# A change to a kernel

A Trainium2 kernel in Tile. Each change is traced through the code before it is run; then its result is given, and at the end why.

## The inputs

From the reference program:

~~~python
D_MODEL = 1024
BATCH = 1
SEQ = 512
DEPTH = 1
HG_HEADS = 4
HG_DK = 128
HG_DV = 128
HG_WIDTH = HG_HEADS * HG_DK
HG_CHUNK = 64
DA_HEADS = 4
DA_HEAD = 64
DA_VDIM = 2 * DA_HEAD
DA_QK_WIDTH = DA_HEADS * 2 * DA_HEAD
DA_WIDTH = DA_HEADS * DA_VDIM
Q_BLOCK = 128
ROPE_THETA = 10000.0
N_GROUPS = 4
EXPERTS_PER_GROUP = 8
N_EXPERTS = N_GROUPS * EXPERTS_PER_GROUP
TOP_K = 2
D_FF_EXPERT = 512
MOE_BLOCK = 128
EPS = 1e-6
IN_COLS = 4 * HG_WIDTH + 2 * DA_QK_WIDTH + DA_WIDTH + 2 * D_MODEL
N_MEM = 256
RMS_EPS = 1e-6
RW_HEADS = 8
RW_HEAD_DIM = 64
RW_WIDTH = RW_HEADS * RW_HEAD_DIM
RW_DECAY_LORA = 64
RW_AAA_LORA = 64
RW_GATE_LORA = 128
RW_GN_EPS = 64e-5
DSA_HEADS = 8
DSA_HEAD_DIM = 64
DSA_WIDTH = DSA_HEADS * DSA_HEAD_DIM
DSA_KV_RANK = 128
IDX_HEADS = 4
IDX_DIM = 64
IDX_TOPK_MAX = 256
X_HEADS = 4
X_HEAD_DIM = 256
X_WIDTH = X_HEADS * X_HEAD_DIM
N_EXPERTS_2 = N_GROUPS * EXPERTS_PER_GROUP
TOP_K_INNER = 2
D_EXPERT = 512
MOE_BLOCK_2 = 256
RW_COLS = sum(RW_SIZES)
def setup_inputs(seed=0):
    out = dict(first_inputs(seed))
    for name, value in second_inputs(seed + 1).items():
        if name != "x":
            out[name + "_2"] = value
    return out
def setup_inputs(seed=0):
    import zlib
    import numpy as np
    out = dict(_drawn_inputs(seed))
    spreads = {}
    factors = {'rw_w2_2': 5.525,
     'rw_a0_2': 3.102,
     'rw_k_k_2': 4.039,
     'rw_k_a_2': 3.235,
     'rw_ln_w_2': 3.67,
     'rw_ln_b_2': 5.35,
     'kv_norm_2': 5.374,
     'b_gate_2': 8.0,
     'norm_cross_2': 6.153,
     'norm_mem_2': 7.185,
     'b_router_g_2': 50.6,
     'b_router_e_2': 31.152,
     'norm_final_2': 7.755,
     'norm_ffn_2': 8.0}
    for name, (base, spread) in spreads.items():
        noise = np.random.default_rng([zlib.crc32(name.encode()), seed]).standard_normal(out[name].shape)
        drawn = base * np.exp(spread * noise) if base else spread * noise
        out[name] = jnp.asarray(drawn.astype(out[name].dtype))
    for name, factor in factors.items():
        out[name] = (out[name] * factor).astype(out[name].dtype)
    return out
~~~

## The kernel

This version passes the check below. Parts that the changes do not touch are left out, as marked.

~~~python
from contextlib import ExitStack
import itertools
import math
import numpy as np
import concourse.bass as bass
import concourse.tile as tile
from concourse import mybir
import concourse._compat as _compat
def _quiet(msg, *args, **kwargs):
    pass
_compat.warn_once_per_call_stack = _quiet
_compat.log.warn_once_per_call_stack = _quiet
# ... lines 13 to 26 left out
D = 1024
# ... lines 28 to 55 left out
        self.parts, self.at, self.n = [], {}, 0
    def add(self, name, a):
        self.at[name] = (self.n, a.shape[1])
# ... lines 59 to 62 left out
def prep(inp):
    g = {k: np.asarray(v) for k, v in inp.items()}
    A = {}
    A["x"] = np.ascontiguousarray(g["x"].reshape(4, 128, D))
# ... lines 67 to 89 left out
    ck = np.concatenate([w[:, 2688:2756], np.zeros((D, 60), np.float32), w[:, 2304:2432]], axis=1)
# ... lines 91 to 109 left out
    A["mem"] = np.ascontiguousarray(g["mem_2"].reshape(2, 128, D))
# ... lines 111 to 140 left out
class Net:
    def __init__(self, tc, ins, out, at, dump=None):
        self.tc, self.nc, self.I, self.out, self.at = tc, tc.nc, ins, out, at
        self.dump = dump or {}
        self.es = ExitStack()
        self.pinned, self.late, self.moe_pool = False, None, None
        self.todo, self.ready, self.cur, self.rest, self.bufs = [], [], [], [], {}
# ... lines 148 to 151 left out
    def split(self, hi, lo, src, scale=None, lo_eng=None):
# ... lines 153 to 159 left out
    def pin(self, i):
        if self.pinned:
            self.tc.keep_in_program_order(i)
    def mm(self, *a, **k):
        self.pin(self.nc.tensor.matmul(*a, **k))
# ... lines 165 to 169 left out
    def persistent(self):
        tc, nc, es = self.tc, self.nc, self.es
        self.P = es.enter_context(tc.tile_pool(name="persist", bufs=1))
        self.ps = es.enter_context(tc.tile_pool(name="ps", bufs=1, space=PSUM))
        P = self.P
        self.acc = P.tile([128, 4, D], F32, name="acc")
# ... lines 176 to 198 left out
        return self.ps.tile(list(shape), dt, name="ps_" + tag, tag=tag, bufs=bufs)
    def banks(self, *tags):
        self.bset, self.nbank = tags, -1
    def _norm_tile(self, x, out, wk, junk):
# ... lines 203 to 205 left out
        nc.scalar.activation(ss[:, 1:2], ss[:, 0:1], AF.Sqrt, scale=1.0 / D, bias=self.eps)
# ... lines 207 to 213 left out
    def half_square(self, t, i, junk, vector=False):
        self._square(vector, junk, self.acc[:, t, i * 512:(i + 1) * 512], self.nq[:, i, t:t + 1])
    def sqrt_table(self):
        self.tc.keep_in_program_order(self.nc.scalar.activation(self.nq[:, 2, 0:1], self.eps, AF.Sqrt))
    def row_scale(self):
        nc, nq = self.nc, self.nq
        with self.tc.high_priority():
            nc.vector.tensor_add(nq[:, 2, :], nq[:, 0, :], nq[:, 1, :])
            nc.scalar.activation(nq[:, 2, :], nq[:, 2, :], AF.Sqrt, scale=1.0 / D, bias=self.eps)
            nc.vector.reciprocal(self.r, nq[:, 2, :])
    def _norm4(self, outs):
        with self.tc.high_priority():
            for t in range(4):
                r = self.r[:, t:t + 1]
                if t == 1:
                    self.nc.scalar.activation(outs[t], self.acc[:, t, :], AF.Copy, scale=r)
                else:
                    self.nc.vector.tensor_scalar(outs[t], self.acc[:, t, :], r, None, op0=ALU.mult)
    def _norm_tp(self, xs, gain, hi, lo):
# ... lines 233 to 238 left out
        for k, b in enumerate(banks):
            nc.scalar.activation(hi[:, k, :w], b[:, :w], AF.Copy, scale=gain[:, k:k + 1])
            nc.vector.scalar_tensor_tensor(lo[:, k, :w], b[:, :w], gain[:, k:k + 1], hi[:, k, :w].bitcast(F32),
                                           op0=ALU.mult, op1=ALU.subtract)
    def tok_sums(self, b, sq, c, ind):
        g = ind.shape[1]
        for t in range(4):
            self.nc.tensor.matmul(b[:, t, c:c + g], sq[:, t * 128:(t + 1) * 128], ind, start=True, stop=True)
# ... lines 247 to 258 left out
    def wslot(self, src, pool, tag="wslot", n=None):
        k = src.shape[1] // 512
        t = pool.tile([128, k, 512], F32, name="wslot", tag=tag, bufs=self.bufs.get((pool, tag)))
# ... lines 262 to 270 left out
    def ahead(self, n):
        while self.todo and len(self.ready) < n:
            pool, tag = next(self.where)
            pool = {"late": self.late, "moe": self.moe_pool}.get(pool, pool)
            src, c = self.todo.pop(0)
            self.ready.append(self.wslot(src, pool, tag, c))
# ... lines 277 to 325 left out
    def dense1(self, rings, late):
        tc, nc, I = self.tc, self.nc, self.I
# ... lines 328 to 332 left out
        self.plan(halves(I["wd1"], 0, 27), [], [(es.enter_context(tc.tile_pool(name="ring1", bufs=2)), "wslot")])
# ... lines 334 to 338 left out
        xin = big("C", (128, 4, D))
# ... lines 340 to 352 left out
        with tc.high_priority():
            for t in range(4):
                self._norm_tile(xin[:, t, :], xin[:, t, :], wk, junk=self.acc[:, t, :])
        self._norm_tp([xin[:, t, :] for t in range(4)], col("norm_mix"), hT[0], hT[1])
        raw = self.acc
# ... lines 358 to 361 left out
        mn = big("D", (128, 2, D))
# ... lines 363 to 377 left out
        for k in range(8):
# ... lines 379 to 381 left out
            nc.scalar.activation(mT[:, k, :], b, AF.Copy, scale=self.nmem[:, k:k + 1])
# ... lines 383 to 419 left out
        for t in range(4):
            sq = k4([128, 1024])
            nc.gpsimd.tensor_mul(sq, raw[:, t, :], raw[:, t, :])
            nc.vector.reduce_sum(ss[:, t], sq.rearrange("p (i h d) -> p i h d", i=2, h=8), axis=AX.X)
        nc.scalar.activation(ss, ss, AF.Sqrt, scale=1.0 / 64, bias=self.eps)
# ... lines 425 to 445 left out
        def scales(r):
            nc.scalar.activation(r, r, AF.Sqrt, scale=1.0 / 128, bias=self.eps)
            nc.vector.reciprocal(r, r)
        rd = A.tile([128, 4, 8], F32, name="onr", bufs=2)
        for h in range(4):
            vh = dv[:, :, h * 128:(h + 1) * 128]
            aT = B.tile([128, 4, 512], F32, name="aT", bufs=2)
            for i in range(4):
# ... lines 454 to 459 left out
                for m, b in enumerate(sb):
# ... lines 461 to 464 left out
                    nc.scalar.activation(pe[:, :n], b[:, :n], AF.Exp, scale=0.125, bias=st[:, 2 + m:3 + m],
# ... lines 466 to 479 left out
            sq = k4([128, 512])
            nc.scalar.activation(sq, b, AF.Square)
            b = self.bank("a", (128, 4, 2))
            self.tok_sums(b, sq, 0, one2)
# ... lines 484 to 493 left out
        th = big("D")
        dense(8, hT, "T", lambda j, b: nc.scalar.activation(th[:, j, :], b, AF.Tanh, scale=0.5))
# ... lines 496 to 510 left out
        av = self.acc.rearrange("p t n -> p (t n)")
# ... lines 512 to 515 left out
        for h in range(4):
# ... lines 517 to 525 left out
            nc.scalar.activation(dr, dr, AF.Exp, scale=-1.0)
            nc.gpsimd.tensor_mul(krel[:, h, :], kk[:, h, :], dr)
            nc.scalar.activation(de, de, AF.Exp, scale=-1.0)
# ... lines 529 to 540 left out
        for m in range(4):
# ... lines 542 to 577 left out
            sq = k2([128, 4, 128])
            nc.scalar.activation(sq, bo, AF.Square)
            b = self.bank("a", (128, 8))
            for h in range(4):
                nc.tensor.matmul(b[:, 2 * h:2 * h + 2], sq[:, h, :], one2, start=True, stop=True)
# ... lines 583 to 586 left out
        def gate(i):
            gt[i] = big("gt%d" % i)
            dense(8, hT, "T", lambda j, b: nc.scalar.activation(gt[i][:, j, :], b, AF.Tanh, scale=0.5))
        for i in range(4):
            gate(i)
        yh = [big("D", dt=F32R), big("E", dt=F32R)]
        og = B.tile([128, 4, 512], F32, name="aT", bufs=2)
        def ev_og(j, b):
            s = og[:, j, :]
            nc.scalar.activation(s, b, AF.Tanh, scale=0.5)
# ... lines 597 to 611 left out
        for i in range(2):
            def ev_hg(j, b, i=i):
# ... lines 614 to 617 left out
                nc.scalar.activation(mx[0][:, c, :], t, AF.Copy, scale=0.5)
# ... lines 619 to 621 left out
        for t in range(4):
            nc.scalar.dma_start(self.acc[:, t, :], I["x"][t])
# ... lines 624 to 626 left out
        late()
        m32 = self.late.tile([128, 8, 256], F32, name="m32", tag="xg")
        nc.scalar.dma_start(m32, self.memd)
        self.mem = [self.late.tile([128, 2, 4, 256], F32R, name="ms", tag="wslot", bufs=3) for _ in range(2)]
        for i in range(2):
            def ev_o(j, b, i=i):
                a = self.acc[:, j, i * 512:(i + 1) * 512]
# ... lines 634 to 657 left out
    def keys_values(self):
        nc = self.nc
        self.kvd = self.dram.tile([2, 2, 128, 4, 256], F32, name="kvd")
        t = self.late.tile([128, 4, 512], F32R, name="kvo", tag="xg")
# ... lines 662 to 689 left out
    def route_half(self, i, tmp, fill=None):
# ... lines 691 to 695 left out
        if i:
            xl = self.late.tile([128, 4, 512], F32, name="xl", tag="xg")
# ... lines 698 to 705 left out
        for t in range(4):
# ... lines 707 to 709 left out
            for k in range(4):
                c = i * 512 + k * 128
                self.pin(nc.tensor.transpose(b[:, k * 128:(k + 1) * 128], self.acc[:, t, c:c + 128], self.c("ident")))
# ... lines 713 to 725 left out
        for t in range(4):
            self._square(0 if i else t, tmp([128, 512]), self.acc[:, t, i * 512:(i + 1) * 512], self.rs[:, t, i:i + 1])
        rs = self.rs
        if i:
            for t in range(4):
                nc.scalar.activation(rs[:, t, 3:4], rs[:, t, 1:2], AF.Sqrt, scale=1.0 / D, bias=rs[:, t, 2:3])
# ... lines 732 to 734 left out
        else:
            nc.scalar.activation(rs[:, 0, 3:4], rs[:, 0, 0:1], AF.Sqrt)
            nc.vector.tensor_scalar(rs[:, :, 2], rs[:, :, 0], 1.0 / D, 1e-6, op0=ALU.mult, op1=ALU.add)
# ... lines 738 to 740 left out
    def moe(self, W, ring, after=None):
        tc, nc = self.tc, self.nc
        es = ExitStack()
        L = es.enter_context(tc.tile_pool(name="moe", bufs=1))
        self.moe_pool = es.enter_context(tc.tile_pool(name="ringm", bufs=NM))
        acc, cm, br, rs, lps, gain = self.acc, self.cm, self.br, self.rs, self.lps, self.gain
# ... lines 747 to 753 left out
        xgs = lambda: self.late.tile([128, 8, 256], F32, name="xg", tag="xg")
        yys = lambda: self.late.tile([128, 2, D], F32R, name="yy", tag="yy", bufs=1)
# ... lines 756 to 760 left out
        xs = [L.tile([128, 4, D], F32R, name="xs%d" % i) for i in range(2)]
        for t in range(4):
            r = rs[:, t, 4:5]
            if t < 2:
                nc.scalar.activation(xs[0][:, t, :], acc[:, t, :], AF.Copy, scale=r)
                nc.vector.scalar_tensor_tensor(xs[1][:, t, :], acc[:, t, :], r, xs[0][:, t, :].bitcast(F32),
                                               op0=ALU.mult, op1=ALU.subtract)
            else:
                x = L.tile([128, D], F32, name="xn", tag="oh")
                nc.scalar.activation(x, acc[:, t, :], AF.Copy, scale=r)
# ... lines 771 to 797 left out
        M = L.tile([128, 4, 2, 32], F32, name="M", tag="s1")
# ... lines 799 to 812 left out
        mt = L.tile([128, 4, 2, 32], F32, name="mt", tag="hidT")
# ... lines 814 to 821 left out
        key = L.tile([128, 4, 2], F32, name="key")
        nc.vector.scalar_tensor_tensor(key, mf[:, :, 0:2], 64.0, rk[:, 0], op0=ALU.mult, op1=ALU.add)
        nc.vector.scalar_tensor_tensor(key, rk[:, 1], 1984.0, key, op0=ALU.mult, op1=ALU.add)
# ... lines 825 to 827 left out
        gm = L.tile([128, 4, 32, 2], F32R, name="gm")
        def weights():
            g2 = L.tile([128, 4, 4], F32, name="ge2")
            nc.vector.tensor_tensor(g2, lg[:, :, 0:4], mv[:, 0, :, 0:1].broadcast_to([128, 4, 4]), op=ALU.subtract)
            nc.scalar.activation(g2, g2, AF.Exp)
            gw = L.tile([128, 8, 4], F32, name="gw")
            nc.vector.reduce_sum(gw[:, 0, :], g2, axis=AX.X)
            nc.vector.reciprocal(gw[:, 1, :], gw[:, 0, :])
            nc.vector.tensor_sub(gw[:, 2, :], mv[:, 1, :, 1], mv[:, 1, :, 0])
            nc.scalar.activation(gw[:, 3, :], gw[:, 2, :], AF.Exp)
            nc.vector.tensor_scalar(gw[:, 4, :], gw[:, 3, :], 1.0, None, op0=ALU.add)
            nc.vector.reciprocal(gw[:, 5, :], gw[:, 4, :])
            nc.vector.tensor_mul(G[:, :, 0], gw[:, 1, :], gw[:, 5, :])
            nc.vector.tensor_mul(G[:, :, 1], G[:, :, 0], gw[:, 3, :])
            nc.vector.tensor_tensor(mt, M, G[:, :, :, None].broadcast_to([128, 4, 2, 32]), op=ALU.mult)
            nc.vector.tensor_add(M[:, :, 0, :], mt[:, :, 0, :], mt[:, :, 1, :])
            self.split(gm[:, :, :, 0], gm[:, :, :, 1], M[:, :, 0, :])
        def gather(oh, n, xg, ks=range(8)):
            for k in ks:
                b = self.bank("a")
                for t in range(4):
                    for i in range(2):
                        self.mm(b[:, :n], xs[i][:, t, k * 128:(k + 1) * 128], oh[:, t, :n],
                                start=(t == 0 and i == 0), stop=(t == 3 and i == 1))
                nc.scalar.activation(xg[:, k, :n], b[:, :n], AF.Copy, scale=gain[:, k:k + 1])
        def scat(sid):
            S = L.tile([128, 512], F32R, name="S")
            nc.vector.tensor_scalar(S, krow[:, 0, :], sid, None, op0=ALU.is_equal)
            nc.vector.scalar_tensor_tensor(S, krow[:, 1, :], sid, S.bitcast(F32), op0=ALU.is_equal, op1=ALU.add)
            return S
        def up(xg, c0, ws, last=False):
            m = 128 // len(ws)
            hb = []
            for j in range(2):
                b = self.bank("d%d" % j)
                for k in range(8):
                    if last and k % 4 == 0 and (j or k):
                        self.warm("d2", 50, self.oneb)
                    for e, w in enumerate(ws):
                        r = slice(e * m, e * m + m)
                        self.mm(b[r, :], xg[:, k, c0 + e * m:c0 + e * m + m], w(2 * j + k // 4)[:, k % 4, :],
                                start=(k == 0), stop=(k == 7))
                hb.append(b)
            s1 = L.tile([128, 512], F32, name="s1")
            nc.scalar.activation(s1, hb[0], AF.Silu)
            nc.vector.tensor_mul(s1, hb[1], s1)
            return s1
        def turned(s1):
            b = self.bank("d2", (128, 4, 128))
            for f in range(4):
                self.pin(nc.tensor.transpose(b[:, f, :], s1[:, f * 128:(f + 1) * 128], ident))
            hT = L.tile([128, 4, 128], F32, name="hidT")
            nc.scalar.activation(hT, b, AF.Copy)
            return hT
        def runs(last):
            x = (0, 512, 768, 1024) if last else (0, 512, 1024)
            return [slice(*x) for x in zip(x, x[1:])]
        def down(hT, ws, gcol, last=False):
            m = 128 // len(ws)
            yy = yys()
            y = [yy[:, i, :] for i in range(2)]
            for c in runs(last):
                b = self.bank("a")[:, :c.stop - c.start]
                for f in range(4):
                    for e, w in enumerate(ws):
                        r = slice(e * m, e * m + m)
                        self.mm(b[r, :], hT[:, f, r], w(4 + c.start // 512)[:, f, c.start % 512:c.start % 512 + b.shape[1]],
                                start=(f == 0), stop=(f == 3))
                nc.scalar.activation(y[0][:, c], b, AF.Copy, scale=gcol)
                nc.vector.scalar_tensor_tensor(y[1][:, c], b, gcol, y[0][:, c].bitcast(F32),
                                               op0=ALU.mult, op1=ALU.subtract)
            return y
        def scatter(S, y, done=lambda t, c: None, last=False):
            for c in runs(last):
                for t in range(4):
                    b = self.bank("a")[:, :c.stop - c.start]
                    for i in range(2):
                        self.mm(b, S[:, t * 128:(t + 1) * 128], y[i][:, c], start=(i == 0), stop=(i == 1))
                    nc.vector.tensor_add(acc[:, t, c], acc[:, t, c], b)
                    done(t, c)
# ... lines 908 to 914 stand in the diff
            n = nc.values_load(exi[0:1, 16:17], min_val=0, max_val=15)
            with tc.For_i(0, n):
                e = nc.values_load(exi[0:1, 0:1], min_val=0, max_val=31)
                io = L.tile([128, 128], F32, name="x_io", tag="s1")
                nc.vector.memset(io, -1.0)
                nc.vector.tensor_scalar(io[:, 0:64], iota[:, 0:64], xt[:, 1, 0:1], None, op0=ALU.add)
                nc.vector.tensor_add(sid[0:64], pidx[0:64], xt[0:64, 1, 0:1])
                oh = L.tile([128, 4, 256], F32R, name="oh")
                og = L.tile([128, 2, 128], F32, name="x_og", tag="hidT")
                bg = self.bank("d2", (128, 2))
                for t in range(4):
                    nc.vector.tensor_scalar(oh[:, t, 0:128], io, key[:, t, 0:1], None, op0=ALU.is_equal)
                    nc.vector.scalar_tensor_tensor(oh[:, t, 0:128], io, key[:, t, 1:2], oh[:, t, 0:128].bitcast(F32),
                                                   op0=ALU.is_equal, op1=ALU.add)
                    for j in range(2):
                        nc.vector.tensor_scalar(og[:, j, :], io, key[:, t, j:j + 1], G[:, t, j:j + 1],
                                                op0=ALU.is_equal, op1=ALU.mult)
                    nc.vector.tensor_add(og[:, 0, :], og[:, 0, :], og[:, 1, :])
                    nc.tensor.matmul(bg, og[:, 0, :], onec, start=(t == 0), stop=(t == 3))
                gc = L.tile([128, 1], F32, name="gc", bufs=4)
                nc.vector.tensor_copy(gc, bg[:, 0:1])
                xg = xgs()
                gather(oh, 128, xg)
                ws = {}
                def w(i):
                    if i not in ws:
                        ws[i] = self.wslot(W[e, i], ring)
                    return ws[i]
                y = down(turned(up(xg, 0, [w])), [w], gc)
# ... lines 944 to 949 stand in the diff
                nc.vector.tensor_copy(xt[:, 0, 0:15], xt[:, 3, 0:15])
                nc.vector.tensor_copy(exi[:, 0:15], xt[:, 3, 0:15])
        krow = L.tile([128, 2, 512], F32, name="krow", tag="krow")
        gcs = []
        def blocks():
            ex = L.tile([128, 4, 32], F32, name="ex")
            e7 = L.tile([128, 32, 16], F32, name="e7", tag="oh")
            nc.vector.tensor_tensor(e7[:, :, 0:7], cnt[:, :, None].broadcast_to([128, 32, 7]),
                                    m64[:, None, :].broadcast_to([128, 32, 7]), op=ALU.is_gt)
            nc.vector.reduce_sum(ex[:, 0, :], e7[:, :, 0:7], axis=AX.X)
            nc.vector.memset(ex[:, 1, :], 1.0)
            nc.vector.tensor_tensor_scan(ex[:, 2, :], ex[:, 1, :], ex[:, 0, :], 0.0, op0=ALU.mult, op1=ALU.add)
            xt = L.tile([128, 4, 16], F32, name="xt")
            i16 = iota[:, 0:16]
            e8 = e7.rearrange("p e i -> p (e i)").rearrange("p (i e) -> p i e", e=32)
            nc.vector.tensor_tensor(e8, i16[:, :, None].broadcast_to([128, 16, 32]),
                                    ex[:, 2, None, :].broadcast_to([128, 16, 32]), op=ALU.is_ge)
            nc.vector.reduce_sum(xt[:, 0, :], e8, axis=AX.X)
            nc.vector.tensor_tensor(e8, e8, ex[:, 0, None, :].broadcast_to([128, 16, 32]), op=ALU.mult)
            nc.vector.reduce_sum(xt[:, 1, :], e8, axis=AX.X)
            nc.vector.tensor_sub(xt[:, 1, :], i16, xt[:, 1, :])
            nc.vector.tensor_scalar(xt[:, 1, :], xt[:, 1, :], 2048.0, 2048.0, op0=ALU.mult, op1=ALU.add)
            nc.vector.scalar_tensor_tensor(xt[:, 1, :], xt[:, 0, :], 64.0, xt[:, 1, :], op0=ALU.mult, op1=ALU.add)
            nc.vector.tensor_scalar(xt[:, 0, :], xt[:, 0, :], 31.0, None, op0=ALU.min)
            exi = L.tile([128, 17], I32, name="exi")
            nc.vector.tensor_copy(exi[:, 0:16], xt[:, 0, :])
            nc.vector.tensor_copy(exi[:, 16:17], ex[:, 2, 31:32])
# ... lines 977 to 983 stand in the diff
                nc.vector.scalar_tensor_tensor(oh[:, t, :], iota[:, 0:256], kq[:, t, 1:2], oh[:, t, :].bitcast(F32),
                                               op0=ALU.is_equal, op1=ALU.add)
            return oh
        def gates(oh):
            b = self.bank("a", (128, 2, 2, 2))
            for q in range(2):
                for t in range(4):
                    e = 2 * (len(gcs) + q)
                    self.mm(b[:, q].rearrange("p e i -> p (e i)"), oh[:, t, q * 128:q * 128 + 128],
                            gm[:, t, e:e + 2, :].rearrange("p e i -> p (e i)"), start=(t == 0), stop=(t == 3))
            gc = L.tile([128, 2], F32, name="gc", bufs=4)
            for e in range(2):
                r = slice(e * 64, e * 64 + 64)
                nc.vector.reduce_sum(gc[r], b[r, :, e, :], axis=AX.X)
            gcs.extend([gc[:, 0:1], gc[:, 1:2]])
        oh, xgb, steps = onehot(0), [xgs()], iter(())
        self.filled(32)
        self.banks("a0", "a1", "a2", "a3", "d3")
        gather(oh, 256, xgb[0])
        self.pinned = True
        for p in range(16):
            q, last = p // 2, p == 15
            ws = {}
            def half(e):
                def w(i):
                    while (i, e) not in ws:
                        n = len(ws)
                        ws[n // 2, n % 2] = self.next()
                    return ws[i, e]
                return w
            hs = [half(0), half(1)]
            s1 = up(xgb[q], (p % 2) * 128, hs, last)
            units = []
            if p == 0:
                weights()
                for j in range(2):
                    b = self.bank("a")
                    for t in range(4):
                        self.pin(nc.tensor.transpose(b[:, t * 128:(t + 1) * 128],
                                                     key[:, t, j:j + 1].to_broadcast([128, 128]), ident))
                    nc.scalar.activation(krow[:, j, :], b, AF.Copy)
                gates(oh)
                oh = onehot(2)
            elif p < 14:
                if p % 2 == 0 or p == 1:
                    gates(oh)
                    xgb.append(xgs())
                units = range(8) if p == 1 else range(4 * (p % 2), 4 * (p % 2) + 4)
            gather(oh, 256, xgb[-1], units)
            if not units:
                for _ in range(4):
                    next(steps, None)
            hT = turned(s1)
            for _ in steps:
                pass
            sid = L.tile([128, 1], F32, name="sid", bufs=2)
            nc.vector.tensor_scalar(sid, pidx, 128.0 * p, None, op0=ALU.add)
            S = scat(sid)
            if last:
                self.sqrt_table()
            y = down(hT, hs, gcs[p], last)
            def done(t, c):
# ... lines 1046 to 1051 stand in the diff
                xt, exi = blocks()
            if p % 2 and p < 13:
                oh = onehot(p + 3)
        for _ in steps:
            pass
        if not after:
# ... lines 1058 to 1063 stand in the diff
        a = [W[2 * p + e, i] for p in range(16) for i in range(6) for e in range(2)]
        return a[:-2] + [(x, 256) for x in a[-2:]]
    def dense2(self):
        tc, nc, I = self.tc, self.nc, self.I
        es = ExitStack()
        A = es.enter_context(tc.tile_pool(name="d2a", bufs=1))
        wk = es.enter_context(tc.tile_pool(name="d2w", bufs=1))
        self.plan(halves(I["wd2"], 0, 27), [], [(es.enter_context(tc.tile_pool(name="ring2", bufs=2)), "wslot")])
        k2 = lambda shape, dt=F32: wk.tile(shape, dt, name="k2", bufs=4)
        k3 = lambda shape, dt=F32: wk.tile(shape, dt, name="k3", bufs=3)
        big = lambda tag, shape=(128, 4, 512), dt=F32: A.tile(list(shape), dt, name=tag, tag=tag)
        dense = lambda nk, act, mode, evac, pre="d", pool=(): self.dense(nk, act, mode, evac, wk, split_bufs=3, pre=pre, pool=pool)
        ident = self.c("ident")
        n = sum(v[1] for v in self.at["cols2"].values())
        cols = A.tile([128, n], F32, name="cols2")
        nc.scalar.dma_start(cols, I["cols2"])
        col = lambda nm: self.col(cols, "cols2", nm)
        X4 = big("X4", (128, 2048))
        bd64, mgram = A.tile([128, 128], F32, name="bd64"), X4[:, 1856:1984]
        nc.scalar.dma_start(bd64, self.col(I["consts2"], "consts2", "bd64"))
        nc.scalar.dma_start(mgram, self.col(I["consts2"], "consts2", "mgram"))
        hT = [big("hT%d" % i, (128, 8, 512), F32R) for i in range(2)]
        self.pinned = True
        self.warm("d1", 90, self.oneb)
        self.pinned = False
        xn = big("X2", (128, 4, D))
        self._norm4([xn[:, t, :] for t in range(4)])
        self._norm_tp([xn[:, t, :] for t in range(4)], col("norm_mix_2"), hT[0], hT[1])
        xd = self.dram.tile([128, 4, D], F32, name="xd")
        nc.scalar.dma_start(xd, self.acc)
        lora = big("lora", (128, 512))
        nc.scalar.dma_start(lora, I["lora"])
        kvn = X4[:, 1600:1728]
        r2 = I["rows2"]
        nc.gpsimd.dma_start(kvn, bass.AP(tensor=r2.tensor, offset=r2.offset, ap=[[0, 128], [1, 128]]))
        cc = X4[:, 1984:2030]
        omu, hw0, ha0, oka, hbg, hka = cc[:, 0:14], cc[:, 14:18], cc[:, 18:22], cc[:, 22:26], cc[:, 26:42], cc[:, 42:46]
        nc.vector.tensor_scalar(omu, col("shift_mu_2"), -1.0, 1.0, op0=ALU.mult, op1=ALU.add)
        nc.vector.tensor_scalar(hw0, col("rw_w0_2"), 0.5, None, op0=ALU.mult)
        nc.vector.tensor_scalar(ha0, col("rw_a0_2"), 0.5, None, op0=ALU.mult)
        nc.vector.tensor_scalar(hka, col("rw_k_a_2"), 0.5, None, op0=ALU.mult)
        nc.vector.tensor_scalar(oka, hka, -1.0, 1.0, op0=ALU.mult, op1=ALU.add)
        nc.vector.tensor_scalar(hbg, col("b_gate_2"), 0.5, None, op0=ALU.mult)
        mu = col("shift_mu_2")
        def shifted(dst, b, j):
            nc.scalar.activation(dst, b, AF.Copy, scale=omu[:, j:j + 1])
            nc.vector.scalar_tensor_tensor(dst[:, 1:512], b[:, 0:511], mu[:, j:j + 1], dst[:, 1:512],
                                           op0=ALU.mult, op1=ALU.add)
        D1 = big("pT", (128, 2048))
        qix = D1[:, 0:1024].rearrange("p (h t) -> p h t", h=2)
        kix = D1[:, 1024:1536]
        ckw = D1[:, 1536:2048].rearrange("p (t n) -> p t n", t=4)
        xw = big("xw", (128, 512))
        xg = A.tile([128, 512], F32, name="xg")
        def ev_misc(j, b):
            if j < 2:
                shifted((xw, xg)[j], b, 12 + j)
            else:
                nc.scalar.activation(qix[:, j - 2, :], b, AF.Copy)
        dense(8, hT, "T", ev_misc)
        rr, kr, vr = big("r"), big("k"), big("v")
        dense(8, hT, "T", lambda j, b: shifted(kr[:, j, :], b, 4 + j))
        AR = self.acc.rearrange("p t n -> p (t n)").rearrange("p (q c s n) -> p q c s n", q=4, c=8, s=2)
        BK = big("X2", (128, 4, 8, 2, 64))
        v4 = lambda t: t.rearrange("p (c t) -> p c t", t=64)
        v5 = lambda t: t.rearrange("p (m u t) -> p m u t", u=2, t=64)
        B3 = BK.rearrange("p q (m u) s n -> p q m (u s) n", u=2)
        kx, bx = B3[:, :, :, 0:4:3, :], B3[:, :, :, 1:3, :]
        hs = A.tile([128, 4, 8], F32, name="hs")
        pair = bd64[:, 0:128:64]
        bn = self.bank("a", (128, 4, 8))
        for p in range(4):
            sq = k2([128, 512])
            nc.scalar.activation(sq, kr[:, p, :], AF.Square, scale=col("rw_k_k_2")[:, p:p + 1])
            self.tok_sums(bn, sq, 2 * p, pair)
        nc.scalar.activation(hs, bn, AF.Sqrt)
        nc.vector.tensor_scalar(hs, hs, 1e-12, 2.0, op0=ALU.max, op1=ALU.mult)
        nc.vector.reciprocal(hs, hs)
        nc.scalar.activation(xw[0:64], xw[0:64], AF.Tanh)
        nc.scalar.activation(xg, xg, AF.Tanh, scale=0.5)
# ... lines 1144 to 1147 left out
        for p in range(4):
# ... lines 1149 to 1152 left out
            nc.scalar.activation(ld, wb[0], AF.Tanh, scale=0.5, bias=hw0[:, p:p + 1])
            th = tmp[:, p, 1]
            nc.scalar.activation(th, wb[1], AF.Tanh, scale=0.5, bias=ha0[:, p:p + 1])
# ... lines 1156 to 1161 left out
            nc.scalar.activation(cum, cum, AF.Exp, scale=-1.0)
# ... lines 1163 to 1216 left out
        nc.vector.tensor_scalar(xg, xg, 0.5, 0.5, op0=ALU.mult, op1=ALU.add)
# ... lines 1218 to 1246 left out
        def ev_ck(j, b):
# ... lines 1248 to 1252 left out
            nc.scalar.activation(wT, b[64:68], AF.Copy, scale=1.0 / 16)
# ... lines 1254 to 1288 left out
        def select():
            for i in range(1, 4):
# ... lines 1291 to 1294 left out
                for _ in range(16):
                    self.pin(nc.vector.max(m8, sc[:, :n]))
                    self.pin(nc.vector.match_replace(sc[:, :n], m8, sc[:, :n], -3.0e38))
# ... lines 1298 to 1351 left out
        sq = k3([128, 512])
        for t in range(4):
            nc.scalar.activation(sq[:, 0:128], ckw[:, t, :], AF.Square, accum_out=cs[:, 0, t:t + 1])
        nc.scalar.activation(cs[:, 0, :], cs[:, 0, :], AF.Sqrt, scale=1.0 / 128, bias=self.eps)
# ... lines 1356 to 1363 left out
        def ev_g(i, j, b):
            nc.scalar.activation(gt[i][:, j, :], b, AF.Tanh, scale=0.5, bias=hbg[:, 4 * i + j:4 * i + j + 1])
# ... lines 1366 to 1372 left out
        for c in range(8):
# ... lines 1374 to 1394 left out
            if c < 7:
# ... lines 1396 to 1403 left out
                for e in range(2):
                    x = slice(e * 64, e * 64 + 64)
                    if c:
                        self.pin(nc.vector.tensor_add(Sn[x, :, x], Sn[x, :, x], bs[x]))
# ... lines 1408 to 1437 left out
        for p in range(4):
            sq = k2([128, 512])
            nc.scalar.activation(v4(sq), AR[:, p, :, 1, :], AF.Square)
            self.tok_sums(bn, sq, 2 * p, pair)
        nc.scalar.activation(gs, bn, AF.Sqrt, scale=1.0 / 64, bias=e64)
# ... lines 1443 to 1467 left out
        for p in range(4):
            bo_ = self.bank(("d3", "a3")[p % 2])
            for i in range(4):
# ... lines 1471 to 1476 left out
                for e, b in enumerate(sb):
# ... lines 1478 to 1482 left out
                    nc.scalar.activation(pe[:, :n], b[:, :n], AF.Exp, scale=0.125, bias=st[:, 1:2], accum_out=st[:, 2:3])
# ... lines 1484 to 1509 left out
        for i in range(2):
            def ev_b(j, b, i=i):
# ... lines 1512 to 1515 left out
                nc.scalar.activation(mx[0][:, c, :], t, AF.Copy, scale=0.5)
# ... lines 1517 to 1519 left out
        nc.scalar.dma_start(self.acc, xd)
        for i in range(2):
            def ev_o(j, b, i=i):
                a = self.acc[:, j, i * 512:(i + 1) * 512]
                nc.vector.tensor_add(a, a, b)
                self.half_square(j, i, k2([128, 512]))
# ... lines 1526 to 1529 left out
        self.warm("a0", 120, self.oneb)
        self.pinned = False
        self.row_scale()
        es.close()
    def cross(self, rings, late):
        tc, nc, I = self.tc, self.nc, self.I
        es = ExitStack()
        A = es.enter_context(tc.tile_pool(name="xa", bufs=1))
        rings([I["wd2"][j] for j in range(35, 43)])
        ex = ExitStack()
        B = ex.enter_context(tc.tile_pool(name="xb", bufs=1, side="right"))
        k2 = lambda shape: A.tile(shape, F32, name="k2", bufs=4)
        ident = self.c("ident")
        n = sum(v[1] for v in self.at["cols2"].values())
        cols = A.tile([128, n], F32, name="cols2")
        nc.scalar.dma_start(cols, I["cols2"])
        col = lambda nm: self.col(cols, "cols2", nm)
        hT = [A.tile([128, 8, 512], F32R, name="hT0"), B.tile([128, 8, 512], F32R, name="hT1")]
        xn = [x[:, t, :] for x in (B.tile([128, 2, D], F32, name="xn%d" % i, tag="q%d" % i) for i in range(2)) for t in range(2)]
        self._norm4(xn)
        self._norm_tp(xn, col("norm_cross_2"), hT[0], hT[1])
        oT = []
        self.ahead(2)
        for i in range(2):
            kv = [[B.tile([128, 4, 256], F32R, name="kv%d%d" % (v, x)) for x in range(2)] for v in range(2)]
            for v, (hi, lo) in enumerate(kv):
                raw = lo.bitcast(F32)
                (nc.gpsimd if i else nc.sync).dma_start(raw, self.kvd[v, i])
                for k in range(4):
                    self.split(hi[:, k, :], lo[:, k, :], raw[:, k, :], lo_eng=nc.gpsimd)
            kT, vM = kv[0], [t.rearrange("p (m k) n -> p m (k n)", m=2) for t in kv[1]]
            qT = [B.tile([128, 4, 512], F32R, name="q%d" % x) for x in range(2)]
            self.dense(8, hT, "T", lambda j, b: self.split(qT[0][:, j, :], qT[1][:, j, :], b), A, split_bufs=3)
            oT.append(A.tile([128, 2, 4, 512], F32R, name="oT%d" % i, tag="hT0" if i else "oT"))
            for h in range(2):
                pT = [B.tile([128, 2, 512], F32R, name="xpT%d" % x, bufs=1) for x in range(2)]
                for g in range(2):
                    b = self.bank("a0", (128, 2, 256))
                    for u in range(2):
                        for d in range(2):
                            k, t = 2 * h + d, slice((2 * g + u) * 128, (2 * g + u + 1) * 128)
                            self.mm3(b[:, u, :], [x[:, k, t] for x in qT], [x[:, k, :] for x in kT], d == 0, d == 1)
                    st = A.tile([128, 4, 2], F32, name="st", bufs=4)
                    nc.vector.reduce_max(st[:, 0, :], b, axis=AX.X)
                    nc.vector.tensor_scalar(st[:, 1, :], st[:, 0, :], -1.0 / 16, None, op0=ALU.mult)
                    pe = k2([128, 2, 256])
                    for u in range(2):
                        nc.scalar.activation(pe[:, u, :], b[:, u, :], AF.Exp, scale=1.0 / 16, bias=st[:, 1, u:u + 1],
                                             accum_out=st[:, 2, u:u + 1])
                    nc.vector.reciprocal(st[:, 3, :], st[:, 2, :])
                    nc.vector.tensor_tensor(pe, pe, st[:, 3, :, None].broadcast_to([128, 2, 256]), op=ALU.mult)
                    b = self.bank("a1", (128, 2, 256))
                    for u in range(2):
                        for j in range(2):
                            nc.tensor.transpose(b[:, j, u * 128:(u + 1) * 128], pe[:, u, j * 128:(j + 1) * 128], ident)
                    t = slice(g * 256, (g + 1) * 256)
                    self.split(pT[0][:, :, t], pT[1][:, :, t], b)
                for d in range(2):
                    b = self.bank("a%d" % (2 + d))
                    k = 2 * h + d
                    for m in range(2):
                        self.mm3(b, [x[:, m, k * 128:(k + 1) * 128] for x in vM], [x[:, m, :] for x in pT], m == 0, m == 1)
                    self.split(oT[i][:, 0, k, :], oT[i][:, 1, k, :], b)
        ex.close()
        late()
        act = [[oT[k // 4][:, x, k % 4, :] for k in range(8)] for x in range(2)]
        for i in range(2):
            def ev_o(j, b, i=i):
                a = self.acc[:, j, i * 512:(i + 1) * 512]
                nc.vector.tensor_add(a, a, b)
            self.dense(8, act, "N", ev_o, A, split_bufs=3)
            self.route_half(i, k2)
        es.close()
    def final_gain(self, space):
        self.gf = space.rearrange("p k n -> p (k n)")[:, 0:D]
        r2 = self.I["rows2"]
        self.nc.sync.dma_start(self.gf, bass.AP(tensor=r2.tensor, offset=r2.offset + 128, ap=[[0, 128], [1, D]]))
    def final(self):
        tc, nc, I = self.tc, self.nc, self.I
        with tc.tile_pool(name="fin", bufs=1) as A:
# ... lines 1610 to 1621 stand in the diff
    N.persistent()
    def rings(es, n, table, name, first):
        pre = es.enter_context(tc.tile_pool(name="route", bufs=1, side="right"))
        o, w = at[table][name]
        N.route_load(pre, I["wr%d" % n], I["br%d" % n], I[table][:, o:o + w])
        x, y = [(es.enter_context(tc.tile_pool(name="ring" + c, bufs=b, side="right")), "wslot")
                for c, b in (("x", 2), ("y", NRING))]
        w = N.pairs(I["wm%d" % n])
        k = len(first)
        z, yy, xg, m = ("late", "wslot"), ("late", "yy"), ("late", "xg"), ("moe", "wslot")
        seq = [x] * 2 + [y] * NRING
        if k == 11:
            turn = [x] * 2 + [y] + [m] * NM + [y] * (NRING - 1) + [z] * 3
            seq += [z, yy]
        else:
            seq += [z] * 3 + [x] * 2 + [y] + [yy] + [y] * 5 + [xg] + [m] * NM
            turn = [y] + [z] * 3 + [x] * 2 + [y] * (NRING - 1) + [m] * NM
        N.plan(first + w, seq, turn)
        r.append(x[0])
    def late(es):
        N.late = es.enter_context(tc.tile_pool(name="late", bufs=2, side="right"))
        N.bufs = {(N.late, "wslot"): 3, (N.late, "yy"): 1}
    es, r = ExitStack(), []
    N.dense1(lambda first: rings(es, 1, "cols1", "norm_moe", first), lambda: late(es))
    N.d("x1", N.acc)
    N.moe(I["wm1"], r.pop())
    es.close()
    N.banks("a0", "a1", "a2", "a3")
    N.d("x2", N.acc)
    N.dense2()
    N.d("h1", N.acc)
    es = ExitStack()
    N.cross(lambda first: rings(es, 2, "cols2", "norm_ffn_2", first), lambda: late(es))
    N.d("h2", N.acc)
    N.moe(I["wm2"], r.pop(), after=N.final_gain)
    N.d("h3", N.acc)
    N.final()
    es.close()
    N.es.close()
_NAMES = ["x", "wd1", "wr1", "br1", "wm1", "cols1", "rows1", "rope", "consts", "constsm", "consts2",
          "wd2", "wr2", "br2", "wm2", "cols2", "rows2", "mem", "lora", "g2", "wukv"]
def kernel(**inputs):
    import concourse.bacc as _bacc
    from concourse.bass_utils import run_bass_kernel_spmd as _run
    A = prep(inputs)
    at = A.pop("_at")
    nc = _bacc.Bacc("TRN2", target_bir_lowering=False, num_devices=1, dynamic_dma_scratch_size=8192)
    I = {}
    arrays = {}
    for name in _NAMES:
        a = np.ascontiguousarray(A[name])
        arrays["in_%s_dram" % name] = a
        I[name] = nc.dram_tensor("in_%s_dram" % name, a.shape, mybir.dt.from_np(a.dtype), kind="ExternalInput").ap()
    out = nc.dram_tensor("out_0_dram", (4, 128, D), F32, kind="ExternalOutput").ap()
    with tile.TileContext(nc, schedule_with_timeline_sim=True) as tc:
        net(tc, I, out, at)
    r = _run(nc, [arrays], core_ids=[0])
    return r.results[0]["out_0_dram"].reshape(1, T, D)
~~~

## The check

Each version is built for the chip and then run in the instruction-level simulator with its race detector on. The run must end, and the outputs must be finite and agree with the reference within bounds. A version can fail by a data race, a semaphore race, a deadlock, NaN or inf, wrong values, a read of memory that it has not written, or a refusal by the build. The simulator fills memory that was never written with NaN and refuses most reads of bytes that still belong to an earlier tile. Tile gives a tile its slot at its first write; tiles of one tag take their slots in the order in which the code first writes them, while other ready work may be reordered; a deadlock over slots is found when the kernel is built.

## Change 1, to the kernel above

~~~diff
--- before.py
+++ after.py
@@ -908,7 +908,12 @@
                     yield
         def square(t, c):
             if c.stop % 512 == 0:
-                self.half_square(t, c.stop // 512 - 1, L.tile([128, 512], F32, name="sq", tag="s1"), t == 3 and c.stop == D)
+                v = t > 1 and c.stop == D
+                self.half_square(t, c.stop // 512 - 1, L.tile([128, 512], F32, name="sq", tag="hidT" if v else "s1"), v)
+        def gained():
+            if after:
+                for t in range(2):
+                    nc.vector.tensor_mul(self.z[:, t, :], acc[:, t, :], self.gf)
         def extra():
             sid = L.tile([128, 1], F32, name="x_sid")
             nc.vector.memset(sid, -1.0)
@@ -944,6 +949,7 @@
                 for _ in scatter(scat(sid), y, square):
                     pass
                 self.row_scale()
+                gained()
                 nc.vector.tensor_copy(xt[:, 2, 0:15], xt[:, 1, 1:16])
                 nc.vector.tensor_copy(xt[:, 1, 0:15], xt[:, 2, 0:15])
                 nc.vector.tensor_copy(xt[:, 3, 0:15], xt[:, 0, 1:16])
@@ -977,7 +983,7 @@
             return xt, exi
         def onehot(p):
             kq = L.tile([128, 4, 2], F32, name="kq", bufs=2)
-            nc.vector.tensor_scalar(kq, key, -128.0 * p, None, op0=ALU.add)
+            self.pin(nc.vector.tensor_scalar(kq, key, -128.0 * p, None, op0=ALU.add))
             oh = L.tile([128, 4, 256], F32R, name="oh")
             for t in range(4):
                 nc.vector.tensor_scalar(oh[:, t, :], iota[:, 0:256], kq[:, t, 0:1], None, op0=ALU.is_equal)
@@ -1046,6 +1052,7 @@
                 if last:
                     if t == c.start == 0 and after:
                         after(xgs())
+                        self.z = xgs().rearrange("p k n -> p (k n)").rearrange("p (t n) -> p t n", t=2)
                     square(t, c)
             steps = scatter(S, y, done, last)
             if p == 1:
@@ -1058,6 +1065,7 @@
             self.warm("d0", 110, self.oneb)
         self.pinned = False
         self.row_scale()
+        gained()
         extra()
         es.close()
     def pairs(self, W):
@@ -1610,12 +1618,11 @@
             ys = [A.tile([128, D], F32, name="y%d" % t) for t in range(4)]
             for t in range(4):
                 x, r = self.acc[:, t, :], self.r[:, t:t + 1]
-                if t == 1:
-                    nc.scalar.activation(ys[t], x, AF.Copy, scale=r)
-                    nc.gpsimd.tensor_mul(ys[t], ys[t], self.gf)
+                if t < 2:
+                    nc.scalar.activation(ys[t], self.z[:, t, :], AF.Copy, scale=r)
                 else:
                     nc.vector.scalar_tensor_tensor(ys[t], x, r, self.gf, op0=ALU.mult, op1=ALU.mult)
-            for t in (0, 2, 3, 1):
+            for t in (0, 2, 1, 3):
                 nc.sync.dma_start(self.out[t], ys[t])
 def net(tc, I, out, at, dump=None):
     N = Net(tc, I, out, at, dump)
~~~

### Trace

**Step 1. The diff, hunk by hunk.**
- `square`: for the second half and `t > 1` the scratch `sq` moves from tag `s1` to tag `hidT` (pool `moe`), squared with `vector=True`. Other cases keep `s1`.
- `gained()`: new. With `after` set, two vector `tensor_mul` write `self.z[:, t, :]` from `acc[:, t, :]` and `self.gf`, for t = 0 and 1.
- `extra()`: calls `gained()` after `row_scale()` inside the `For_i` loop.
- `onehot`: the `kq` instruction is pinned.
- `done`: after `after(xgs())`, `self.z` is a second `xgs()` tile, viewed as [128, 2, 1024].
- End of `moe`: `gained()` runs after `row_scale()` and before `extra()`.
- `final`: rows 0 and 1 are a scalar Copy of `self.z` scaled by `r`; the gpsimd multiply goes; output order becomes 0, 2, 1, 3.

**Step 2. The scratch under `hidT`.** Pool `moe` has `bufs=1`. The tile is [128, 512] F32, 2048 bytes per partition, and `hT` is [128, 4, 128] F32, also 2048 bytes. At p = 15, `hT = turned(s1)` is written, `down(hT, ...)` reads it, and then `scatter` runs `done` and `square`. The new `sq` is first written after the last read of `hT` in program order, and none of those reads needs `sq`. In `extra` the order under this tag is `x_og`, `hidT`, then `sq` from `square`; `x_og` is last read by the `bg` matmuls, ahead of `turned`. Tag `hidT` gives no cycle.

**Step 3. Does the narrower use of `s1` or the new engine choice leave a partial sum unwritten?** `half_square(t, i, junk, vector)` still receives `self.nq[:, i, t:t + 1]` for each t and i. At the last pass the runs end at 512, 768 and 1024, and `c.stop % 512 == 0` holds for 512 and 1024, giving i = 0 and 1. All eight columns are still written. The body of `_square` is left out; it already takes both values of its first argument in `half_square`.

**Step 4. The pin on `kq`.** In the second `moe` call `onehot(0)` runs while `self.pinned` is false, so there the pin does nothing. Later calls come at p = 0 (`onehot(2)`) and at odd p up to 11. At p = 0 the instruction reads `key`, complete since before the loop, and writes a `kq` with `bufs=2`. Nothing written earlier in the program needs this `kq`: `weights()`, which must finish reading `M` (tag `s1`) so that `up`'s `s1` can have its slot, stands before it in program order. Ordering `kq` after earlier vector work adds no backward edge.

**Step 5. Shapes and operands of `z`.** `xgs()` gives [128, 8, 256] F32, 8192 bytes per partition. `"p k n -> p (k n)"` gives 2048 elements, and `t=2` gives n = 1024 = D. `self.gf` is the first 1024 elements of its own tile. Both inputs and the output of the multiply are SBUF F32 on the vector engine, which is legal, and no PSUM is involved.

**Step 6. Values in `final`.** `z[:, t, :]` holds acc times gain, and scaling it by `r` gives the former product in another order of rounding. `acc` changes again in each `extra` trip, and `gained()` there rewrites `z` after `scatter`. With zero trips, the call before `extra()` supplies it. The numbers would be right if the program could be ordered.

**Step 7. Who holds the slots of tag `xg` in pool `late`?** The pool is opened with `bufs=2`, and `N.bufs = {(N.late, "wslot"): 3, (N.late, "yy"): 1}` has no entry for `xg`. `xgs` is `self.late.tile([128, 8, 256], F32, name="xg", tag="xg")` without `bufs`, so the tag has two slots.

The main loop starts with `xgb[0]` and appends at p = 1, 2, 4, 6, 8, 10 and 12, giving `xgb[7]` last. `q = p // 2`, so:
- first trip: p = 0 reads `xgb[0]`, and p = 1 fills `xgb[1]` in the other slot;
- middle trip: p = 6 reads `xgb[3]` and starts `xgb[4]`, in the slot that `xgb[2]` had at p = 4 and 5;
- end: p = 14 and 15 read `xgb[7]`, while the slot of `xgb[6]` is free after p = 13.

At p = 15 `after(xgs())` calls `final_gain`, whose DMA writes `gf` into the slot of `xgb[6]`. The new `self.z` takes the slot of `xgb[7]` at its first write in the outer `gained()`; `up` at p = 15 is the last reader of `xgb[7]` and is already behind. Up to here both tiles fit.

**Step 8. Is a slot left for the tile inside `extra`?** The loop body has `xg = xgs()` and `gather(oh, 128, xg)`, whose activation writes `xg[:, k, :n]`. This is a third tile of the tag, first written after `gf` and `z`. It needs one of them released, and a tile is released only after all its accessors:
- `gf` is read by `gained()` further down the same loop body, and by `scalar_tensor_tensor(ys[t], x, r, self.gf, ...)` in `final`;
- `z` is written by `gained()` further down the same body, and read by `activation(ys[t], self.z[:, t, :], ...)` in `final`.

Before the change `gf` held one slot and the former slot of `xgb[7]` served this tile, so the loop fitted exactly.

**Step 9. Could reordering release a slot early?** `final` reads `self.r` and `self.acc`, and both are written in the loop by `row_scale()` and `scatter`. Its rows cannot precede the loop. In the body, `gained()` reads `acc` after `scatter`, which needs `down`, `up` and then `xg`. So `xg` waits for a release that itself waits for work depending on `xg`: a cycle. The trip count `n` being a runtime value does not help, because the body is built whatever `n` is. A slot cycle of this kind is found at the build.

**Step 10. The first `moe` call.** There `after` is None, so `gf` and `z` are never made, `gained()` emits nothing, and `extra`'s `xg` has its slot. The fault belongs to the second call, with `after=N.final_gain`.

**Step 11. Remaining place.** The new output order in `final` only permutes DMAs of distinct `ys` tiles to distinct rows, so nothing overlaps.

**Step 12. Weighing.** The scratch move, the pin, the shapes and the arithmetic all close. The one fault is three live tiles on the two slots of `late`/`xg`: `gf`, `z` and the `xg` of `extra`. It does not depend on timing or data, and it is met while the kernel is being built. The forecast is a deadlock over slots.

Verdict before the run: it deadlocks (chance of passing: 4 in 100).

### Result

The version deadlocked.

~~~text
DeadlockException: Deadlock detected!
Tile wslot_16815 (needed by I-16816, InstDMACopy from kernel.py::263) is waiting for a slot of tag 'wslot' (without tag= or offset=, a tile's tag is its name) of pool 'ringx' (bufs=2); all of that tag's slots are held by wslot_16802, wslot_16808.
Tile xg_16720 (needed by I-16730, InstActivation from kernel.py::852) is waiting for a slot of tag 'xg' (without tag= or offset=, a tile's tag is its name) of pool 'late' (bufs=2); all of that tag's slots are held by xg_16577, xg_16579.
Tile ps_d3_16771 (needed by I-16772, InstMatmult from kernel.py::164) is waiting for a slot of tag 'd3' of pool 'ps' (bufs=1); all of that tag's slots are held by ps_d3_16721.
Tile ps_a0_16781 (needed by I-16782, InstMatmult from kernel.py::164) is waiting for a slot of tag 'a0' of pool 'ps' (bufs=1); all of that tag's slots are held by ps_a0_16731.
Tile ps_a1_16791 (needed by I-16792, InstMatmult from kernel.py::164) is waiting for a slot of tag 'a1' of pool 'ps' (bufs=1); all of that tag's slots are held by ps_a1_16741.
If the tiles on a line above must be live at the same time, raise bufs= for their tag or give some of them another tag.
  line 1683, in kernel: with tile.TileContext(nc, schedule_with_timeline_sim=True) as tc:
~~~

## Trying a fix

Steps 7 to 9 found it: xg_16720 is `extra`'s `xg`, blocked at the `gather` activation by xg_16577 and xg_16579, `gf` and `z`; the ringx and PSUM lines follow. `z` needs another place: `late`/`wslot` has three 8192-byte slots, and `extra` loads through ringx.

~~~diff
--- before.py
+++ after.py
@@ -1053,5 +1053,5 @@
                     if t == c.start == 0 and after:
                         after(xgs())
-                        self.z = xgs().rearrange("p k n -> p (k n)").rearrange("p (t n) -> p t n", t=2)
+                        self.z = self.late.tile([128, 2, D], F32, name="z", tag="wslot", bufs=3)
                     square(t, c)
             steps = scatter(S, y, done, last)
~~~

With `z` out of tag `xg`, `gf` keeps one slot and `extra`'s tile takes the other, as before the change. `z` is 8192 bytes, the size of the weight tiles under `wslot`, so no space should be added. Its first write follows all 192 weight tiles of the main loop, whose readers do not need `z`, and `late` stays open through `final`. What remains is a hidden second fault, perhaps in left-out ring code or the `hidT` scratch; that seems unlikely. Chance of passing: 88 in 100.

The patched version passed the check.

The pass confirms the cause and that `z` fits under `wslot`; the patched version was not run on a chip. The patch cures the fault for the check and takes back no other line of the change. It gives up one of three `wslot` slots of `late` through `final`, after the main loop's weights. `ringx` follows from `r.append(x[0])`; that no left-out ring code needs the slot rested on a guess, and the run raised no objection. The other hunks were not run alone.

## Why change 1 failed

The deciding rule, that a tile's slot is held until all its accessors are done, comes from the framework's release per tile and agrees with the message. Before the change only `gf` stayed live through the loop, so the second slot of `xg` was left for the tile of `gather`.

On a chip. The build stops while the instructions are being ordered, so no program exists and nothing reaches a chip.

The trace in hindsight. The forecast was right, and by the real cause. Steps 7 to 9 decided it, and they hold. Step 3 leans on the left-out body of `_square`, and step 4 on the unprinted behaviour of `keep_in_program_order`. The message lists no wait on `hidT` or `s1`. The patched version keeps the scratch move, the pin, the scaling of `z` in `final` and the new output order, and its pass settles those doubts for the check.

To carry over. When a change adds a long-lived tile to a shared tag, here one that lives across a loop, count the tiles of that tag still live at each later first write under it, including ones held for later use, against its `bufs`. Look at where each one's last accessor stands, not only its first write. A tile that finds no free slot merely waits if some holder can be released without it; it deadlocks when every release depends on work that needs the waiting tile.
